# A change to a kernel

A Trainium2 kernel in raw Bass. Each change is traced through the code before it is run; then its result is given, and at the end why.

## The inputs

From the reference program:

~~~python
D_MODEL = 2048
BATCH = 1
SEQ = 256
DEPTH = 1
MEM_LEN = 256
EPS = 1e-6
POOL_WINDOWS = (2, 4, 8, 16)
POOL_GROUP_DIM = D_MODEL // 8
POOL_DIM = POOL_GROUP_DIM * len(POOL_WINDOWS)
HGRN_DK = 128
HGRN_DV = 128
HGRN_HEADS = D_MODEL // 256
HGRN_DIM = HGRN_HEADS * HGRN_DK
MIX_DIM = POOL_DIM + HGRN_DIM
IN_DIM = POOL_DIM + 4 * HGRN_DIM
CHUNK = 64
XATTN_HEADS = 4
XATTN_HEAD_DIM = D_MODEL // XATTN_HEADS
N_GROUPS = 4
EXPERTS_PER_GROUP = 4
N_EXPERTS = N_GROUPS * EXPERTS_PER_GROUP
TOP_K_INNER = 2
D_EXPERT = D_MODEL // 4
DEPTH_2 = 2
MIX_A = D_MODEL
MIX_B = D_MODEL
MIX = MIX_A + MIX_B
H_A = 8
DV_A = MIX_A // H_A
DK_A = DV_A // 2
QK_A = H_A * DK_A
H_B = 8
DB = MIX_B // H_B
CONV_W = 4
LRU_C = 8.0
SEG_SIZES = [2 * QK_A, MIX_A, MIX_A, MIX_A, H_A, H_A, MIX_B, MIX_B]
SPLIT_AT = [int(s) for s in np.cumsum(SEG_SIZES)[:-1]]
N_IN = int(sum(SEG_SIZES))
_drawn_inputs = setup_inputs
def setup_inputs(seed=0):
    out = dict(first_inputs(seed))
    for name, value in second_inputs(seed + 1).items():
        if name != "x":
            out[name + "_2"] = value
    return out
def setup_inputs(seed=0):
    import zlib
    import numpy as np
    out = dict(_drawn_inputs(seed))
    spreads = {}
    factors = {'norm_xattn': 3.342,
     'norm_mem': 5.196,
     'norm_ffn': 2.679,
     'i_bias_2': 49.152,
     'head_norm_g_2': 4.895,
     'b_a_2': 64.0,
     'b_x_2': 38.924,
     'final_g_2': 8.478}
    for name, (base, spread) in spreads.items():
        noise = np.random.default_rng([zlib.crc32(name.encode()), seed]).standard_normal(out[name].shape)
        drawn = base * np.exp(spread * noise) if base else spread * noise
        out[name] = __import__('jax').numpy.asarray(drawn.astype(out[name].dtype))
    for name, factor in factors.items():
        out[name] = (out[name] * factor).astype(out[name].dtype)
    return out
~~~

## The kernel

This version passes the check below. Parts that the changes do not touch are left out, as marked.

~~~python
from contextlib import ExitStack
import concourse.bass as bass
from concourse import mybir
ALU = mybir.AluOpType
ACT = mybir.ActivationFunctionType
AX = mybir.AxisListType
F32 = mybir.dt.float32
F32R = mybir.dt.float32r
I32 = mybir.dt.int32
U8 = mybir.dt.uint8
P = 128
S = 256
TT = S // P
D = 2048
KT = D // P
EPS = 1e-6
COLS = 512
HEADS = 8
DK = 128
XHEADS = 4
XD = D // XHEADS
GROUPS = 4
PER_GROUP = 4
EXPERTS = GROUPS * PER_GROUP
# ... lines 25 to 29 left out
CHUNKS = 4
HALVES = 2 * CHUNKS
HSLOTS = 4
RAW_FREE = HALVES
# ... lines 34 to 39 left out
        self.eng, self.sem, self.n = eng, sem, 0
# ... lines 41 to 44 left out
    def wait(self):
        self.eng.wait_ge(self.sem, self.n)
def vec_table():
    rows, tiles, at = {}, [], 0
    def put(name, n):
        nonlocal at
        rows[name] = (len(tiles), at)
# ... lines 52 to 56 left out
    at = 0
    for l in range(LAYERS):
# ... lines 59 to 61 left out
        at = 0
# ... lines 63 to 65 left out
        at = 0
    return rows, tiles
def program(nc, t, out):
    with ExitStack() as ctx:
        def sb(name, shape, dt=F32):
            return ctx.enter_context(nc.sbuf_tensor(name, shape, dt))
        def sem(name):
            return ctx.enter_context(nc.semaphore(name))
        raw = sb("raw", [P, CHUNKS, 4, COLS])
        w_hi = sb("w_hi", [P, HSLOTS, 2, COLS], F32R)
        w_lo = sb("w_lo", [P, HSLOTS, 2, COLS], F32R)
# ... lines 77 to 82 left out
        SC = sb("scratch", [P, 13584])
# ... lines 84 to 86 left out
        pick_r = w_few[:].rearrange("p w c -> p (w c)")[:, 0:TT * S].rearrange("p (t c) -> p t c", t=TT)
# ... lines 88 to 90 left out
        def few_rows(k, parts):
            at = P * (k // 4) + 8 * (k % 4)
# ... lines 93 to 100 left out
        pairs = ctx.enter_context(nc.psum_tensor("pairs", [P, 2, TT, COLS], F32))
        misc = ctx.enter_context(nc.psum_tensor("misc", [P, 4, 512], F32))
# ... lines 103 to 107 left out
        def tiny(n):
            at = small_at[0]
# ... lines 110 to 114 left out
        rstd = tiny(4).rearrange("p (e t) -> p e t", t=TT)
# ... lines 116 to 127 left out
        comb = tiny(TT * GROUPS * (PER_GROUP + 1)).rearrange("p (t g e) -> p t g e", t=TT, g=GROUPS)
# ... lines 129 to 144 left out
        rt_l = tiny(40).rearrange("p (t c) -> p t c", t=TT)
        rt_rank = tiny(4)
        rt_m, rt_m2, rt_m3, rt_dm, rt_w, rt_w1, rt_w2, rt_pg = (tiny(2) for _ in range(8))
# ... lines 148 to 153 stand in the diff
                n *= s
            ap = SC[:, at:at + n]
            if len(shape) == 2:
                return ap.rearrange("p (a b) -> p a b", a=shape[0])
            if len(shape) == 3:
                return ap.rearrange("p (a b c) -> p a b c", a=shape[0], b=shape[1])
            return ap
# ... lines 161 to 174 left out
        X = xf[:, 2048:4096].rearrange("p (h t) -> p h t", h=HEADS)
# ... lines 176 to 191 left out
        x_rows = rounded("x_rows_high", 8208, [P, TT, KT, P])
        x_rows_lo = rounded("x_rows_low", 2048, [P, TT, KT, P])
# ... lines 194 to 198 left out
        gain_b = sc(6160, D)
# ... lines 200 to 208 left out
        rank_row = sc(12976, 16)
        start_f = sc(12996, GROUPS)
        start_i = SC[:, 13000:13000 + GROUPS].bitcast(I32)
        sorted_at = sc(13004, TT)
        win_hi = rounded("win_high", 8320, [P, KT, P])
        win_lo = rounded("win_low", 8320 + KT * P, [P, KT, P])
        crowded = SC[:, 12994:12995].bitcast(I32)
        fullest = sc(12995, 1)
        qm = sc(0, HEADS, S)
        km = sc(2048, HEADS, S)
        XP = sc(4096, 4, S + CONV_W - 1)
# ... lines 220 to 238 left out
        last = [sc(at, TT, COLS) for at in (0, 4096, 5136, 6160)]
# ... lines 240 to 246 left out
        landed = [sem(f"landed{i}") for i in range(CHUNKS)]
        hi_done = sem("hi_done")
        lo_done = sem("lo_done")
        used = sem("used")
        pair_read = [sem(f"pair_read{i}") for i in range(2)]
        act_s = sem("act_s")
        dve_s = sem("dve_s")
# ... lines 254 to 308 left out
        att_o = sem("att_o")
# ... lines 310 to 312 left out
        x_rows_ok = sem("x_rows_ok")
        rt_mm = sem("rt_mm")
        rt_x = sem("rt_x")
        rt_e = sem("rt_e")
        comb_ok = sem("comb_ok")
        slots_in = sem("slots_in")
        group_ok = sem("group_ok")
        rank_mm = sem("rank_mm")
        crowd_ok = sem("crowd_ok")
        part_hi = sem("part_hi")
        part_lo = sem("part_lo")
        x_rows_low_ok = sem("x_rows_low_ok")
        pick_ok = sem("pick_ok")
        picked = sem("picked")
        pick_hi = sem("pick_hi")
        pick_lo = sem("pick_lo")
# ... lines 329 to 338 left out
        gain_in = sem("gain_in")
# ... lines 340 to 385 left out
        decay_rows = sem("decay_rows")
        inv_ok = sem("inv_ok")
# ... lines 388 to 393 stand in the diff
            eng.wait_ge(pair_read[u % 2], u // 2 + PAIR_FREE + 1)
        def finished(eng, h):
            eng.wait_ge(used, h + HALF_FREE)
# ... lines 397 to 399 left out
        for l in (None, 0, 1):
            for name in (("norm_mix", "norm_xattn", "norm_mem", "norm_ffn", "pool_scale", "lb0", "lb1",
# ... lines 402 to 404 left out
                tile, at = rows_at[name]
# ... lines 406 to 409 left out
        def row_source(name):
# ... lines 411 to 417 left out
            src = {"qk_conv": "qk_conv_2", "lru_conv": "lru_conv_w_2", "norm": "norm_g_2",
# ... lines 419 to 423 left out
        def col(name, n=0):
            tile, at = rows_at[name]
            return vecs[:, tile, at + n:at + n + 1]
        def cols(name, n):
            tile, at = rows_at[name]
            return vecs[:, tile, at:at + n]
        at_u, at_h, U, H = 0, 0, {}, {}
# ... lines 431 to 435 left out
        for name, n in (("u", 2), ("f", 2), ("q", 2), ("i", 2), ("g", 2), ("mk", 4), ("mv", 4),
                        ("wout", 4), ("wq", 4), ("wo", 4), ("moe", 48)):
            stage(name, n)
        UNITS_G = 3 * PER_GROUP
        E0 = 2 * PER_GROUP
        def moe_u(g, i):
# ... lines 442 to 447 stand in the diff
            for name, n in (("lru", 8), ("qk", 4), ("wb", 4), ("voz", 12), ("wa", 4 + l)):
                stage(f"{name}{l}", n)
# ... lines 450 to 454 left out
        w_down = t["w_down"][0].rearrange("e (c p) n -> p e c n", p=P)
# ... lines 456 to 459 left out
        def _(sp):
            def chunk(c, count, src):
                sp.wait_ge(hi_done, count)
                sp.wait_ge(lo_done, count)
                sp.dma_start(raw[:, c:c + 1] if len(src.shape) == 4 else raw[:, c], src).then_inc(landed[c], 16)
# ... lines 465 to 478 left out
            for name, (tile, at, n) in ROW_LOADS.items():
                if name != "norm_mix":
                    sp.dma_start(row_stage[at:at + n, tile, :], row_source(name)).then_inc(in_rows, 16)
# ... lines 482 to 504 left out
            for j in range(XHEADS):
                units(H["wq"] + j * HALVES, 1, wq, j * COLS)
                for i in range(2):
                    sp.wait_ge(kv_out[i], 16 * XHEADS)
                if j == 0:
                    sp.wait_ge(pw_mm, 1)
                if j >= 2:
                    sp.wait_ge(att_o, j - 1)
                sp.dma_start(kh[:, j % 2], kT_dram[j]).then_inc(kv_in[j % 2], 16)
                sp.dma_start(vh[:, j % 2], v_dram[j]).then_inc(kv_in[j % 2], 16)
            units(H["wo"], 2, wo, 0)
            sp.wait_ge(att_o, XHEADS)
# ... lines 517 to 535 stand in the diff
                sp.dma_start(w_if, w_in2[l][:, :, IG2:IG2 + 16]).then_inc(wif_in, 16)
                for j in range(4):
                    units(H[f"lru{l}"] + 2 * j * HALVES, 1, w_in2[l], XB2 + j * COLS)
                    for c in range(CHUNKS):
# ... lines 540 to 560 left out
                for j in range(4):
# ... lines 562 to 564 left out
                    sp.dma_start(Dm[:, :, 0:S], both.to_broadcast([P, 2, S])).then_inc(decay_rows, 16)
                    sp.dma_start(Dm[:, :, S:S + P], both[:, :, P:S].to_broadcast([P, 2, P])).then_inc(decay_rows, 16)
                    for r, first in enumerate((V2, O2, ZA2)):
                        units(H[f"voz{l}"] + (3 * j + r) * HALVES, 1, w_in2[l], first + j * COLS)
                if l == LAYERS - 1:
                    sp.wait_ge(bc_mm, 4 * LAYERS)
                    sp.dma_start(gain_e, t["final_g_2"].rearrange("(a d) -> a d", a=1)
                                 .to_broadcast([P, D])).then_inc(gain_in, 16)
# ... lines 573 to 576 left out
            for T in range(TT):
                for c in (0, 2, 1, 3):
# ... lines 579 to 582 left out
                    sp.dma_start(result[:, T, c * COLS:(c + 1) * COLS], last[c][:, T, :]).then_inc(stored, 16)
            sp.wait_ge(stored, 16 * 4 * TT)
        @block.tensor
        def _(pe):
            nc.tensor.sem_inc(used, HALF_FREE)
# ... lines 588 to 603 left out
            def mm_features(r, hi, lo, k, s, q, last):
                for f in range(4):
# ... lines 606 to 609 left out
                    nc.tensor.matmul(o, w_hi[:, s, q, fs], lo[:, k, :], start=False, stop=False,
                                     skip_group_check=True)
                    m = nc.tensor.matmul(o, w_lo[:, s, q, fs], hi[:, k, :], start=False, stop=last,
                                         skip_group_check=True)
# ... lines 614 to 822 left out
            last = XHEADS - 1
# ... lines 824 to 828 left out
            def route_lo(k):
                for T in range(TT):
                    m = nc.tensor.matmul(pairs[:, 0, 0, T * 40:T * 40 + 20], b_lo[:, k, T * P:(T + 1) * P],
                                         w_rout[:, 0, k, :], start=False, stop=k == KT - 1,
                                         skip_group_check=True)
# ... lines 834 to 872 left out
            def ranks():
                pe.wait_ge(group_ok, 1)
                one = ones[:, 0:P]
                both = rt_og.rearrange("p t c -> p (t c)")
                nc.tensor.matmul(misc[:, 1, 0:8], upto, both, start=True, stop=False, skip_group_check=True)
# ... lines 878 to 902 stand in the diff
                    return mm_tokens(r, hi, lo, k, s, q, last, tiles=tiles)
                def mm_window(r, hi, lo, k, s, q, last):
                    for T in range(tiles):
                        o = pairs[:, r, T, :]
                        h, l = (z[:, k, T * P:(T + 1) * P] for z in ((hi, lo) if T else (win_hi, win_lo)))
                        nc.tensor.matmul(o, h, w_hi[:, s, q, :], start=k == 0, stop=False)
# ... lines 909 to 911 left out
                def turn_pick(g):
                    pe.wait_ge(comb_ok, 1)
                    pe.wait_ge(pick_ok, g + 1)
                    pe.wait_ge(pick_lo, 4 + g)
                    if g:
                        pe.wait_ge(hid_lo, PER_GROUP * g)
                    for s in range(tiles):
                        for T in range(TT):
                            nc.tensor.matmul(misc[:, 0, s * (PER_GROUP + 1):(s + 1) * (PER_GROUP + 1)],
                                             pick[:, T, s * P:(s + 1) * P], comb[:, T, g, :],
                                             start=T == 0, stop=T == TT - 1)
                    for s in range(tiles):
                        for T in range(TT):
                            m = nc.tensor.transpose(misc[:, 1, s * S + T * P:s * S + (T + 1) * P],
                                                    pick[:, T, s * P:(s + 1) * P], ident[:])
                    m.then_inc(place_mm, 1)
                def turn_hidden(g, i):
                    pe.wait_ge(hid_ok, PER_GROUP * g + i + 1)
# ... lines 930 to 932 left out
                    else:
                        pe.wait_ge(hid_lo, PER_GROUP * g + i)
# ... lines 935 to 940 left out
                def spread_y(g, n):
# ... lines 942 to 945 left out
                    for T in range(TT):
                        for s in range(tiles):
                            at = place[:, s, T * P:(T + 1) * P]
# ... lines 949 to 952 left out
                for g in range(GROUPS):
                    for i in range(PER_GROUP):
                        for r in range(2):
                            n = 2 * i + r
                            hooks, need = {}, {}
                            if n == 0:
                                need = {0: (pick_lo, 4 + g)}
                                if g == 0:
                                    need = {2 * c: (pick_lo, c + 1) for c in range(4)}
                                if g:
                                    hooks[3] = lambda: spread_y(g - 1, 3)
                                    hooks[6] = lambda: turn_pick(g)
                                else:
# ... lines 966 to 972 stand in the diff
                                 need=need, hooks=hooks)
                    for n in range(4):
# ... lines 975 to 980 left out
                        if g == GROUPS - 1 and n:
                            hooks[7] = lambda: turn_sum(4, n - 1, "moe")
                        unit(pc(moe_u(g, E0 + n)), moe_h(g, E0 + n), n % 2, mm_slots, b_hi, b_lo,
                             need=need, hooks=hooks)
                unit(pc(U["lru0"]), H["lru0"], 0, mm_features, a_hi, a_lo, need=ready(4),
                     hooks={1: lambda: spread_y(GROUPS - 1, 3), 3: lambda: turn_sum(4, 3, "moe")})
# ... lines 987 to 994 stand in the diff
                experts(TT)
            with pe.Else():
# ... lines 997 to 1116 left out
        def _(pool):
# ... lines 1118 to 1141 left out
            for j in range(2):
# ... lines 1143 to 1145 left out
                for gg in range(2):
                    wdw = POOL_WINDOWS[2 * j + gg]
                    uu = u_sb[:, 2 * gg:2 * gg + 2, :]
                    src, dst, s = uu, win_a, 1
                    while s < wdw:
# ... lines 1151 to 1154 left out
                        src, dst, s = dst, (win_b if dst is win_a else win_a), 2 * s
# ... lines 1156 to 1165 left out
            for l in range(2, LEVELS):
# ... lines 1167 to 1171 left out
                g.tensor_tensor(Xv[:, :, 0, :], av[:, :, 0, B - 1:B].to_broadcast([P, n, B]),
                                av[:, :, 0, :], ALU.subtract).then_inc(sub_p, 1)
                pool.wait_ge(lvl_exp, l)
                g.tensor_tensor(Xv[:, :, 0, :], Xv[:, :, 0, :], kv[:, :, 0, :],
                                ALU.mult).then_inc(mul_p, 1)
            pool.wait_ge(o_ss, 1)
# ... lines 1178 to 1183 stand in the diff
            for l in range(LAYERS):
                if l:
# ... lines 1186 to 1197 left out
        def _(act):
            a = nc.scalar
            step = Steps(act, act_s)
            act.dma_start(row_stage[0:16, 0, :], row_source("norm_mix")).then_inc(in_gain, 16)
# ... lines 1202 to 1215 stand in the diff
            def read(ins, u):
                ins.then_inc(pair_read[u % 2], 1)
            def done(u_name, n, h=None):
                finished(act, H[u_name] + (n + 1) * HALVES)
            def squares_of(src, j, event=None, to=sq_part):
# ... lines 1221 to 1311 left out
            def stage_kv(n):
# ... lines 1313 to 1319 left out
                src = bank4(u) if n < 4 else pairs[:, u % 2]
# ... lines 1321 to 1419 left out
            def hidden_hi(g, i):
                act.wait_ge(hid_mm, PER_GROUP * g + i + 1)
                a.activation(b_hi[:, 4 * i:4 * i + 4, :].rearrange("p k t -> p (k t)"),
                             misc[:, 0:2].rearrange("p b c -> p (b c)"), ACT.Copy).then_inc(hid_hi, 1)
            def window_hi(g):
                act.wait_ge(comb_ok, 1)
                act.wait_ge(pick_hi, 4)
                act.wait_ge(picked, 4)
                finished(act, moe_h(g - 1, E0))
                first = nc.values_load(start_i[0:1, g:g + 1], engines=[act.engine], min_val=0, max_val=P)
                a.activation(win_hi[:], a_hi[:, :, bass.ds(first, P)].bitcast(F32), ACT.Copy)\
                 .then_inc(pick_hi, 1)
            def gathered_hi(c):
                act.wait_ge(picked, c + 1)
                for k in range(4):
                    m = a.activation(a_hi[:, 4 * c + k, :],
                                     misc[:, gather_bank(c) + k // 2, (k % 2) * S:(k % 2 + 1) * S],
                                     ACT.Identity, scale=ffn_gain[:, 4 * c + k:4 * c + k + 1])
                m.then_inc(pick_hi, 1)
# ... lines 1439 to 1444 left out
            def y_copy(g, n):
# ... lines 1446 to 1448 left out
                a.activation(y_hi_r[:], pairs[:, n % 2], ACT.Copy).then_inc(y_hi_ok, 1)
            run(2)
            act.wait_ge(rt_x, 1)
# ... lines 1452 to 1457 stand in the diff
                for i in range(PER_GROUP):
                    if i == 0:
# ... lines 1460 to 1471 stand in the diff
                for n in range(4):
                    if n == 0:
# ... lines 1474 to 1483 left out
            def lru_unit(l, m_):
# ... lines 1485 to 1494 left out
                def x_low(T):
                    if T == 0:
                        act.wait_ge(var_ok, 4)
                        act.wait_ge(x_added, 4 * (GROUPS - 1) + 3)
# ... lines 1499 to 1508 left out
                def x_top():
                    act.wait_ge(x_added, 4 * GROUPS)
# ... lines 1511 to 1688 left out
            def tile_scale(T):
                act.wait_ge(rstd_ok, 8 + T)
                act.wait_ge(last_g, 4 + T)
                for c in range(2, 4):
                    a.activation(last[c][:, T, :], last[c][:, T, :], ACT.Identity,
                                 scale=rstd[:, (7 + T) % 2, T:T + 1]).then_inc(last_a, 1)
# ... lines 1695 to 1698 left out
        def _(dve):
            v = nc.vector
            step = Steps(dve, dve_s)
            v.sem_inc(hi_done, RAW_FREE)
            v.sem_inc(lo_done, RAW_FREE)
# ... lines 1704 to 1716 stand in the diff
                dve.wait_ge(n_hi, n + 1)
                for k in range(4):
                    m = v.scalar_tensor_tensor(
                        dst_lo[:, 4 * c + k, :], misc[:, turn_bank(n) + k // 2, (k % 2) * S:(k % 2 + 1) * S],
                        col(gain, 4 * c + k), dst_hi[:, 4 * c + k, :].bitcast(F32), ALU.mult, ALU.subtract)
                m.then_inc(n_lo, 1)
            def variance(event):
# ... lines 1724 to 1726 left out
                v.tensor_scalar(var, var, 1.0 / D, EPS, ALU.mult, ALU.add).then_inc(var_ok, 1)
# ... lines 1728 to 1734 left out
            def windows():
# ... lines 1736 to 1740 left out
                v.reciprocal(inv[:, :, 0:16], inv[:, :, 0:16]).then_inc(inv_ok, 1)
# ... lines 1742 to 1746 left out
            def rows_copy():
                dve.wait_ge(rows_t, 2)
                for i, n in enumerate(row_tiles):
                    first = 0 if i else 16
# ... lines 1751 to 1760 left out
            def lam_more():
                dve.wait_ge(lam_a, 1)
                v.tensor_scalar(lam_t[2], lam_t[1], 1.0, None, ALU.add).then_inc(lam_d, 1)
            def lam_end():
# ... lines 1765 to 1767 left out
                step(v.tensor_scalar(y_, y_, -1.0, None, ALU.add)); step.wait()
                dve.wait_ge(lb_sig, 1)
                step(v.tensor_scalar(t4, y_, 0.0, None, ALU.is_equal)); step.wait()
                step(v.tensor_tensor(y_, y_, t4, ALU.add)); step.wait()
                step(v.reciprocal(y_, y_)); step.wait()
# ... lines 1773 to 1790 left out
            def by_row_x(dst, name, j):
                u = U[name] + j
                finished(dve, H[name] + (j + 1) * HALVES)
                src = pairs[:, u % 2].rearrange("p t c -> p (t c)").rearrange("p (f t) -> p f t", f=4)
# ... lines 1795 to 1939 left out
            def add_unit(name, j):
# ... lines 1941 to 1943 left out
                v.tensor_tensor(xs, pairs[:, u % 2], xs, ALU.add).then_inc(pair_read[u % 2], 1)
# ... lines 1945 to 1957 left out
            def few_low():
                dve.wait_ge(few_hi, 1)
                v.tensor_tensor(w_rout[:, 1], w_rt, w_rout[:, 0].bitcast(F32), ALU.subtract)                 .then_inc(few_lo, 1)
# ... lines 1961 to 1986 left out
            def by_row_low(j):
                dve.wait_ge(x_rows_ok, j + 1)
                for T in range(TT):
                    part = slice(32 * j, 32 * j + 32)
                    m = v.tensor_tensor(x_rows_lo[:, T, :, part],
                                        x[:, T, j * COLS:(j + 1) * COLS].rearrange("p (f k) -> p k f", k=KT),
                                        x_rows[:, T, :, part].bitcast(F32), ALU.subtract)
                m.then_inc(x_rows_low_ok, 1)
            for j in range(3):
                run(3); add_unit("wo", j); run(2); split_lo(3, j, b_hi, b_lo, "norm_ffn"); run(2)
                by_row_low(j); run(1)
# ... lines 1998 to 2003 stand in the diff
            add_unit("wo", 3)
            for k in range(4):
# ... lines 2006 to 2009 left out
                m = v.scalar_tensor_tensor(
                    b_lo[:, 12 + k, :], misc[:, turn_bank(15) + k // 2, (k % 2) * S:(k % 2 + 1) * S],
                    col("norm_ffn", 12 + k), b_hi[:, 12 + k, :].bitcast(F32), ALU.mult, ALU.subtract)
# ... lines 2013 to 2019 stand in the diff
            def b4(ap):
                return ap.to_broadcast([P, TT, 4])
            b4_rank = rt_rank.unsqueeze(1).to_broadcast([P, TT, 4])
            gl, el = rt_l[:, :, 0:4], rt_l[:, :, 4:20]
            rs = rstd[:, 1, :].unsqueeze(2)
            def first_max(dst, src, m):
                s1(v.tensor_tensor(dst, src, b4(m.unsqueeze(2)), ALU.is_equal))
                s1(v.tensor_tensor(dst, dst, b4_rank, ALU.mult))
# ... lines 2028 to 2041 stand in the diff
                s1(v.tensor_tensor(rt_t, b4_rank, b4(rt_m2.unsqueeze(2)), ALU.is_lt))
                v.tensor_tensor(rt_below, rt_t[:, 0, :], rt_t[:, 1, :], ALU.add).then_inc(group_ok, 1)
                variance(3)
            def group_weights():
                dve.wait_ge(rstd_ok, 4)
                s1(v.tensor_tensor(rt_gd, gl, b4(rt_m.unsqueeze(2)), ALU.subtract))
# ... lines 2048 to 2064 stand in the diff
                v.tensor_copy(start_i, start_f)
                s1(v.tensor_tensor(slot_of, rank_row[:, 0:8].rearrange("p (t e) -> p t e", t=TT), at,
                                   ALU.subtract))
                s1(v.tensor_tensor(slot_of, slot_of, rt_og, ALU.mult))
# ... lines 2069 to 2110 stand in the diff
                    for half_at, of in ((0, slot_of), (P, slot_past)):
                        m = v.tensor_scalar(pick_r[:, T, half_at:half_at + P], slot_f[:, half_at:half_at + P],
                                            of[:, T, g:g + 1], None, ALU.is_equal)
                m.then_inc(pick_ok, 1)
            def window_lo(g):
                dve.wait_ge(pick_lo, 4)
                dve.wait_ge(pick_hi, 4 + g)
                finished(dve, moe_h(g - 1, E0))
                first = nc.values_load(start_i[0:1, g:g + 1], engines=[dve.engine], min_val=0, max_val=P)
                v.tensor_copy(win_lo[:], a_lo[:, :, bass.ds(first, P)].bitcast(F32)).then_inc(pick_lo, 1)
            def gathered_lo(c):
                dve.wait_ge(pick_hi, c + 1)
                for k in range(4):
                    m = v.scalar_tensor_tensor(
                        a_lo[:, 4 * c + k, :],
                        misc[:, gather_bank(c) + k // 2, (k % 2) * S:(k % 2 + 1) * S],
                        ffn_gain[:, 4 * c + k:4 * c + k + 1], a_hi[:, 4 * c + k, :].bitcast(F32), ALU.mult,
                        ALU.subtract)
                m.then_inc(pick_lo, 1)
            def comb_copy(g):
                dve.wait_ge(place_mm, g + 1)
                v.tensor_copy(comb_slot.rearrange("p t e -> p (t e)"), misc[:, 0, 0:TT * (PER_GROUP + 1)])\
                 .then_inc(slot_comb, 1)
# ... lines 2134 to 2147 left out
            def hidden_lo(g, i):
                dve.wait_ge(hid_hi, PER_GROUP * g + i + 1)
                v.tensor_tensor(b_lo[:, 4 * i:4 * i + 4, :].rearrange("p k t -> p (k t)"),
                                misc[:, 0:2].rearrange("p b c -> p (b c)"),
                                b_hi[:, 4 * i:4 * i + 4, :].bitcast(F32).rearrange("p k t -> p (k t)"),
                                ALU.subtract).then_inc(hid_lo, 1)
# ... lines 2154 to 2157 left out
            def add_spread(g, n):
                dve.wait_ge(spread, 4 * g + n + 1)
                xs = x[:, :, n * COLS:(n + 1) * COLS]
                v.tensor_tensor(xs, misc[:, 2:4], xs, ALU.add).then_inc(x_added, 1)
            group_choice()
            slots()
# ... lines 2164 to 2172 stand in the diff
                        if g:
# ... lines 2174 to 2185 stand in the diff
                        run(8)
                for n in range(4):
                    if n == 0:
# ... lines 2189 to 2198 left out
            def scale_rows(r, gain, loads, tiles=range(TT)):
                dve.wait_ge(gain_in, 16 * loads)
# ... lines 2201 to 2206 left out
            def gained(j):
                dve.wait_ge(gain_in, 16)
                dve.wait_ge(x_added, 4 * (GROUPS - 1) + j + 1)
# ... lines 2210 to 2212 left out
            def final_variance():
# ... lines 2214 to 2216 left out
                v.tensor_scalar(var, var, 1.0 / D, EPS, ALU.mult, ALU.add).then_inc(var_ok, 1)
            def gained_variance():
# ... lines 2219 to 2227 left out
                v.tensor_scalar(var, var, 1.0 / D, EPS, ALU.mult, ALU.add).then_inc(var_ok, 1)
# ... lines 2229 to 2276 left out
            def conv_tile(l, i, f):
                src = XP[:, f, :]
# ... lines 2279 to 2335 left out
                def s1(ins):
                    step(ins)
                    step.wait()
# ... lines 2339 to 2368 left out
                def s1(ins):
                    step(ins)
                    step.wait()
# ... lines 2372 to 2424 left out
            for l in range(LAYERS):
                for m_ in range(16):
# ... lines 2427 to 2448 left out
                    if m_ <= 7 and m_ % 2 == 1 or 9 <= m_ <= 12:
                        i = m_ // 2 if m_ <= 7 else m_ - 5
                        at = 6 if i == 0 else 4 if i <= 4 else 3
# ... lines 2452 to 2553 left out
~~~

## The check

Each version is built for the chip and then run in the instruction-level simulator with its race detector on. The run must end, and the outputs must be finite and agree with the reference within bounds. A version can fail by a data race, a semaphore race, a deadlock, NaN or inf, wrong values, a read of memory that it has not written, or a refusal by the build. The simulator fills memory that was never written with NaN and refuses most reads of bytes that still belong to an earlier tile. The race detector takes semaphore waits and drains, with what follows from them, as order. Queue order serves between TensorE's matmuls and transposes, except in the row-tile case below; on another engine it does not order a compute instruction's write after an earlier compute instruction's read, whatever the distance. It also counts as data races, when nothing orders them, two engines on one PSUM bank and 32-partition quadrant, reads included; two matmuls from different row tiles of one tiling mode into one bank and quadrant; and two Pool instructions in which different Q7 cores both read or both write the same 16 partitions, the cores being counted from each operand's start partition. A wait on an engine's compute instruction covers its earlier compute instructions. Most reads of SBUF or PSUM bytes last written under another tensor's name are refused, padding included.

## Change 1, to the kernel above

~~~diff
--- before.py
+++ after.py
@@ -148,6 +148,7 @@
         rt_gd, rt_ge, rt_og, rt_sel, rt_t, rt_o1, rt_o2 = (
             tiny(8).rearrange("p (t c) -> p t c", t=TT) for _ in range(7))
         rt_below = rt_o2[:, 0, :]
+        rt_by = SC[:, 13488:13488 + TT * EXPERTS].rearrange("p (t g e) -> p t g e", t=TT, g=GROUPS)
         def sc(at, *shape):
             n = 1
             for s in shape:
@@ -388,6 +389,7 @@
         win_done = sem("win_done")
         xp_zero = sem("xp_zero")
         vx_ones = sem("vx_ones")
+        landed.append(sem("landed_fifth"))
         def turn_bank(n):
             return 0 if n // 4 == 4 else 2 * (n % 2)
         def copied(eng, u):
@@ -442,6 +444,38 @@
             return U["moe"] + UNITS_G * g + i
         def moe_h(g, i):
             return H["moe"] + HALVES * (UNITS_G * g + i)
+        FIFTH_LOADS = 36
+        at_slot = []
+        for n in range(CHUNKS * 48):
+            if n % 5 == 4 and n < 5 * FIFTH_LOADS:
+                at_slot.append(CHUNKS)
+            else:
+                at_slot.append((n - min((n + 1) // 5, FIFTH_LOADS)) % CHUNKS)
+        FEWER_LOADS = FIFTH_LOADS // CHUNKS
+        def chunk_place(h):
+            n = h // 2 - CHUNKS * U["moe"]
+            if 0 <= n < len(at_slot):
+                return at_slot[n]
+            return h // 2 % CHUNKS
+        def chunk_loads(h):
+            u, n = h // HALVES, h // 2 - CHUNKS * U["moe"]
+            if n < 0:
+                return u + 1
+            if n >= len(at_slot):
+                return u + 1 - FEWER_LOADS
+            before = 0 if at_slot[n] == CHUNKS else U["moe"]
+            return before + at_slot[:n + 1].count(at_slot[n])
+        def chunk_before(h):
+            n, at = h // 2 - CHUNKS * U["moe"], chunk_place(h)
+            if n >= len(at_slot):
+                return h - HALVES
+            for b in range(n - 1, -1, -1):
+                if at_slot[b] == at:
+                    return h - 2 * (n - b)
+            return -1 if at == CHUNKS else HALVES * (U["moe"] - 1) + 2 * at
+        def landing(h):
+            at = chunk_place(h)
+            return sc(6160, 4, COLS) if at == CHUNKS else raw[:, at]
         def gather_bank(c):
             return 2 * (c % 2)
         for l in range(LAYERS):
@@ -517,19 +551,29 @@
             sp.dma_start(w_rt[:, :, 0:4], rowview(t["router_group"][0])).then_inc(rt_in, 16)
             sp.dma_start(w_rt[:, :, 4:20], rowview(t["router_expert"][0])).then_inc(rt_in, 16)
             sp.dma_start(ffn_gain, t["norm_ffn"][0].rearrange("(p k) -> p k", p=P)).then_inc(rt_in, 16)
-            sp.dma_start(gain_b, t["norm_final"].rearrange("(a d) -> a d", a=1)
-                         .to_broadcast([P, D])).then_inc(gain_in, 16)
             units(H["wo"] + 2 * HALVES, 2, wo, 2 * COLS)
+            def expert_chunk(h, src):
+                last = chunk_before(h)
+                if last >= 0:
+                    sp.wait_ge(hi_done, RAW_FREE + last + 2)
+                    sp.wait_ge(lo_done, RAW_FREE + last + 2)
+                else:
+                    sp.wait_ge(att_o, XHEADS)
+                sp.dma_start(landing(h), src).then_inc(landed[chunk_place(h)], 16)
             for g in range(GROUPS):
                 for i in range(PER_GROUP):
                     e = PER_GROUP * g + i
                     for r, ww in enumerate((w_gate, w_up)):
                         for c in range(CHUNKS):
-                            chunk(c, moe_h(g, 2 * i + r) + 2 * c + 2, ww[:, e, 4 * c:4 * c + 4, :])
+                            expert_chunk(moe_h(g, 2 * i + r) + 2 * c, ww[:, e, 4 * c:4 * c + 4, :])
                 for n in range(4):
                     for c in range(CHUNKS):
-                        chunk(c, moe_h(g, E0 + n) + 2 * c + 2,
-                              w_down[:, PER_GROUP * g + c, :, n * COLS:(n + 1) * COLS])
+                        expert_chunk(moe_h(g, E0 + n) + 2 * c,
+                                     w_down[:, PER_GROUP * g + c, :, n * COLS:(n + 1) * COLS])
+                    if g == GROUPS - 1 and n == 2:
+                        sp.wait_ge(lo_done, RAW_FREE + H["moe"] + 2 * (5 * FIFTH_LOADS - 1) + 2)
+                        sp.dma_start(gain_b, t["norm_final"].rearrange("(a d) -> a d", a=1)
+                                     .to_broadcast([P, D])).then_inc(gain_in, 16)
             for l in range(LAYERS):
                 if l:
                     sp.wait_ge(mh_lo, 4 * l)
@@ -878,25 +922,24 @@
                 nc.tensor.matmul(misc[:, 1, 4:20].rearrange("p (t c) -> p t c", t=2)[:, :, 0:4], one,
                                  rt_og[:, 0:1, :].to_broadcast([P, 2, 4]), start=False, stop=False,
                                  skip_group_check=True)
-                nc.tensor.matmul(misc[:, 1, 12:16], one, rt_og[:, 1, :], start=False, stop=False,
-                                 skip_group_check=True)
                 pe.wait_ge(group_ok, 2)
                 nc.tensor.matmul(misc[:, 1, 0:12].rearrange("p (t c) -> p t c", t=3), one,
-                                 rt_below.unsqueeze(1).to_broadcast([P, 3, 4]), start=False, stop=True,
+                                 rt_below.unsqueeze(1).to_broadcast([P, 3, 4]), start=False, stop=False,
                                  skip_group_check=True).then_inc(rank_mm, 1)
+                nc.tensor.matmul(misc[:, 1, 12:16], one, rt_og[:, 1, :], start=False, stop=True,
+                                 skip_group_check=True).then_inc(rank_mm, 1)
+            def gather_part(c, rows, first):
+                for k in range(4):
+                    o = misc[:, gather_bank(c) + k // 2, (k % 2) * S:(k % 2 + 1) * S]
+                    for T in range(TT):
+                        m = nc.tensor.matmul(o, rows[:, T, 4 * c + k, :], pick_r[:, T, :],
+                                             start=first and k % 2 == 0 and T == 0,
+                                             stop=not first and T == TT - 1, skip_group_check=True)
+                return m
             def gather(c):
-                if c >= 2:
-                    pe.wait_ge(pick_lo, c - 1)
-                for rows, first, last in ((x_rows, True, False), (x_rows_lo, False, True)):
-                    if c == 0:
-                        pe.wait_ge(x_rows_ok if first else x_rows_low_ok, 4)
-                    for k in range(4):
-                        o = misc[:, gather_bank(c) + k // 2, (k % 2) * S:(k % 2 + 1) * S]
-                        for T in range(TT):
-                            m = nc.tensor.matmul(o, rows[:, T, 4 * c + k, :], pick_r[:, T, :],
-                                                 start=first and k % 2 == 0 and T == 0,
-                                                 stop=last and T == TT - 1, skip_group_check=True)
-                m.then_inc(picked, 1)
+                pe.wait_ge(pick_lo, c - 1)
+                gather_part(c, x_rows, True)
+                gather_part(c, x_rows_lo, False).then_inc(picked, 1)
             pc = pair_count
             def experts(tiles):
                 def mm_slots(r, hi, lo, k, s, q, last):
@@ -966,7 +1009,7 @@
                                     hooks[0] = lambda: gather(2)
                                     hooks[2] = lambda: gather(3)
                             elif g == 0 and n == 1:
-                                hooks[0] = lambda: turn_pick(0)
+                                hooks[2] = lambda: turn_pick(0)
                             elif r == 0:
                                 hooks[2] = lambda: turn_hidden(g, i - 1)
                             unit(pc(moe_u(g, n)), moe_h(g, n), r, mm_window if g else mm_slots, a_hi, a_lo,
@@ -987,8 +1030,13 @@
             route_last()
             ranks()
             pe.wait_ge(pick_ok, 1)
+            pe.wait_ge(x_rows_ok, 4)
+            pe.wait_ge(rank_mm, 2)
             for c in range(2):
-                gather(c)
+                gather_part(c, x_rows, True)
+            pe.wait_ge(x_rows_low_ok, 4)
+            for c in range(2):
+                gather_part(c, x_rows_lo, False).then_inc(picked, 1)
             pe.wait_ge(crowd_ok, 1)
             many = nc.values_load(crowded[0:1, 0:1], engines=[pe.engine], min_val=0, max_val=P)
             with pe.If(many):
@@ -1178,6 +1226,13 @@
             g.tensor_tensor(rs16, ss16, neg_half.to_broadcast([P, 16]), ALU.pow).then_inc(o_rs, 1)
             power(2)
             g.iota(slot_i, pattern=[[1, S]], base=1, channel_multiplier=0).then_inc(slots_in, 1)
+            pool.wait_ge(x_rows_ok, 4)
+            pool.wait_ge(x_rows_low_ok, 3)
+            for T in range(TT):
+                m = g.tensor_tensor(x_rows_lo[:, T, :, 96:128],
+                                    x[:, T, 3 * COLS:4 * COLS].rearrange("p (f k) -> p k f", k=KT),
+                                    x_rows[:, T, :, 96:128].bitcast(F32), ALU.subtract)
+            m.then_inc(x_rows_low_ok, 1)
             power(3)
             power(4)
             power(5)
@@ -1202,14 +1257,13 @@
             state = [0]
             def run(n):
                 for _ in range(n):
-                    h = state[0]
-                    half(h + 1, 16 * (h // HALVES + 1), h % HALVES)
+                    half(state[0])
                     state[0] += 1
-            def half(count, load, i):
-                if i % 2 == 0:
-                    act.wait_ge(landed[i // 2], load)
-                act.wait_ge(used, count)
-                a.activation(w_hi[:, i % HSLOTS], raw[:, i // 2, 2 * (i % 2):2 * (i % 2) + 2, :],
+            def half(h):
+                if h % 2 == 0:
+                    act.wait_ge(landed[chunk_place(h)], 16 * chunk_loads(h))
+                act.wait_ge(used, h + 1)
+                a.activation(w_hi[:, h % HSLOTS], landing(h)[:, 2 * (h % 2):2 * (h % 2) + 2, :],
                              ACT.Copy).then_inc(hi_done, 1)
             def bank4(u):
                 return pairs[:, u % 2].rearrange("p t c -> p (t c)").rearrange("p (f t) -> p f t", f=4)
@@ -1452,6 +1506,7 @@
             a.activation(rt_ge, rt_gd, ACT.Exp).then_inc(rt_e, 1)
             for c in range(2):
                 gathered_hi(c)
+            run(1)
             act.wait_ge(rt_x, 2)
             a.activation(rt_w, rt_dm, ACT.Exp).then_inc(rt_e, 1)
             for g in range(GROUPS):
@@ -1460,12 +1515,13 @@
                         if g:
                             run(3); y_copy(g - 1, 3); run(5)
                         else:
-                            run(1); gathered_hi(2); run(1); gathered_hi(3); run(2)
+                            gathered_hi(2); run(1); gathered_hi(3); run(2)
                     else:
                         run(6); hidden_hi(g, i - 1); run(2)
-                    run(3)
+                    before = 3 if g or i else 5
+                    run(before)
                     silu_gate(g, i)
-                    run(2)
+                    run(5 - before)
                     if i == 0:
                         place_copy(g)
                     run(3)
@@ -1704,13 +1760,13 @@
             for r in range(2):
                 v.sem_inc(pair_read[r], PAIR_FREE)
             state = [0]
-            def half(count, i):
-                dve.wait_ge(hi_done, count)
-                v.tensor_tensor(w_lo[:, i % HSLOTS], raw[:, i // 2, 2 * (i % 2):2 * (i % 2) + 2, :],
-                                w_hi[:, i % HSLOTS].bitcast(F32), ALU.subtract).then_inc(lo_done, 1)
+            def half(h):
+                dve.wait_ge(hi_done, RAW_FREE + h + 1)
+                v.tensor_tensor(w_lo[:, h % HSLOTS], landing(h)[:, 2 * (h % 2):2 * (h % 2) + 2, :],
+                                w_hi[:, h % HSLOTS].bitcast(F32), ALU.subtract).then_inc(lo_done, 1)
             def run(n):
                 for _ in range(n):
-                    half(RAW_FREE + state[0] + 1, state[0] % HALVES)
+                    half(state[0])
                     state[0] += 1
             def split_lo(N, c, dst_hi, dst_lo, gain):
                 n = 4 * N + c
@@ -1998,6 +2054,8 @@
                 if j == 1:
                     few_low()
             dve.wait_ge(slots_in, 1)
+            for i in range(4):
+                v.memset(rt_rank[:, i:i + 1], float(4 - i))
             v.tensor_copy(slot_f, slot_i)
             v.tensor_scalar(upto, causal[:], -0.5, None, ALU.is_ge)
             run(2)
@@ -2013,7 +2071,6 @@
                 if k == 1:
                     m.then_inc(part_lo, 1)
             m.then_inc(n_lo, 1)
-            by_row_low(3)
             def s1(ins):
                 step(ins)
                 step.wait()
@@ -2028,14 +2085,9 @@
                 s1(v.tensor_reduce(rt_m2, dst, AX.X, ALU.max))
                 s1(v.tensor_tensor(dst, dst, b4(rt_m2.unsqueeze(2)), ALU.is_equal))
             def group_choice():
-                for i in range(4):
-                    m = v.memset(rt_rank[:, i:i + 1], float(4 - i))
-                step(m)
-                step.wait()
                 dve.wait_ge(rt_mm, 1)
-                r2 = pairs[:, 0, 0, 0:80].rearrange("p (t w c) -> p t w c", t=TT, w=2)
-                s1(v.tensor_copy(rt_l, r2[:, :, 0, :]))
-                s1(v.tensor_tensor(rt_l, r2[:, :, 1, :], rt_l, ALU.add))
+                s1(v.tensor_reduce(rt_l, pairs[:, 0, 0, 0:80].rearrange("p (t w c) -> p t c w", t=TT, w=2),
+                                   AX.X, ALU.add))
                 s1(v.tensor_reduce(rt_m, gl, AX.X, ALU.max))
                 first_max(rt_og, gl, rt_m)
                 v.sem_inc(group_ok, 1)
@@ -2048,17 +2100,18 @@
                 v.tensor_tensor(rt_gd, rt_gd, rs.to_broadcast([P, TT, 4]), ALU.mult).then_inc(rt_x, 1)
             def slots():
                 dve.wait_ge(rank_mm, 1)
-                s1(v.tensor_copy(rank_row, misc[:, 1, 0:16]))
-                step(v.tensor_tensor(rt_sel, rank_row[:, 0:8].rearrange("p (t e) -> p t e", t=TT), rt_og,
+                step(v.tensor_tensor(rt_sel, misc[:, 1, 0:8].rearrange("p (t e) -> p t e", t=TT), rt_og,
                                      ALU.mult))
-                s1(v.tensor_reduce(fullest, rank_row[:, 12:16], AX.X, ALU.max))
-                step(v.tensor_reduce(sorted_at, rt_sel, AX.X, ALU.add))
-                v.tensor_scalar(crowded, fullest, -float(P), 0.0, ALU.add, ALU.max)\
-                 .then_inc(crowd_ok, 1)
                 step.wait()
+                s1(v.tensor_reduce(sorted_at, rt_sel, AX.X, ALU.add))
                 for T in range(TT):
                     m = v.tensor_scalar(pick_r[:, T, :], slot_f, sorted_at[:, T:T + 1], None, ALU.is_equal)
                 m.then_inc(pick_ok, 1)
+                dve.wait_ge(rank_mm, 2)
+                s1(v.tensor_copy(rank_row, misc[:, 1, 0:16]))
+                s1(v.tensor_reduce(fullest, rank_row[:, 12:16], AX.X, ALU.max))
+                v.tensor_scalar(crowded, fullest, -float(P), 0.0, ALU.add, ALU.max)\
+                 .then_inc(crowd_ok, 1)
             def group_slots():
                 at = start_f.unsqueeze(1).to_broadcast([P, TT, GROUPS])
                 s1(v.tensor_scalar(start_f, rank_row[:, 8:12], float(P), None, ALU.min))
@@ -2069,42 +2122,32 @@
                 s1(v.tensor_scalar(slot_past, slot_of, float(P), None, ALU.is_gt))
                 step(v.tensor_tensor(slot_past, slot_past,
                                      rank_row[:, 0:8].rearrange("p (t e) -> p t e", t=TT), ALU.mult))
+            og_wide = rt_og.unsqueeze(3).to_broadcast([P, TT, GROUPS, PER_GROUP])
             def expert_choice():
-                s1(v.tensor_tensor(rt_l, rt_l, rs.to_broadcast([P, TT, 20]), ALU.mult))
-                for g in range(4):
-                    o = rt_og[:, :, g:g + 1].to_broadcast([P, TT, 4])
-                    if g == 0:
-                        s1(v.tensor_tensor(rt_sel, el[:, :, 0:4], o, ALU.mult))
-                    else:
-                        s1(v.tensor_tensor(rt_t, el[:, :, 4 * g:4 * g + 4], o, ALU.mult))
-                        s1(v.tensor_tensor(rt_sel, rt_sel, rt_t, ALU.add))
+                s1(v.tensor_tensor(rt_by, el.rearrange("p t (g e) -> p t g e", g=GROUPS), og_wide, ALU.mult))
+                s1(v.tensor_reduce(rt_sel, rt_by.rearrange("p t g e -> p t e g"), AX.X, ALU.add))
                 s1(v.tensor_reduce(rt_m, rt_sel, AX.X, ALU.max))
                 first_max(rt_o1, rt_sel, rt_m)
-                s1(v.tensor_scalar(rt_t, rt_o1, -1.0, 1.0, ALU.mult, ALU.add))
-                s1(v.tensor_tensor(rt_sel, rt_sel, rt_t, ALU.mult))
-                s1(v.tensor_scalar(rt_t, rt_o1, -3e38, None, ALU.mult))
-                s1(v.tensor_tensor(rt_sel, rt_sel, rt_t, ALU.add))
+            def other_logit():
+                s1(v.scalar_tensor_tensor(rt_sel, rt_o1, -3e38, rt_sel, ALU.mult, ALU.add))
                 s1(v.tensor_reduce(rt_m3, rt_sel, AX.X, ALU.max))
-                v.tensor_tensor(rt_dm, rt_m3, rt_m, ALU.subtract).then_inc(rt_x, 1)
+                s1(v.tensor_tensor(rt_dm, rt_m3, rt_m, ALU.subtract))
+                v.tensor_tensor(rt_dm, rt_dm, rstd[:, 1, :], ALU.mult).then_inc(rt_x, 1)
             def second_choice():
                 first_max(rt_o2, rt_sel, rt_m3)
                 dve.wait_ge(rt_e, 2)
                 s1(v.tensor_reduce(rt_pg, rt_ge, AX.X, ALU.add))
+                s1(v.scalar_tensor_tensor(rt_pg, rt_w, 1.0, rt_pg, ALU.add, ALU.mult))
                 s1(v.reciprocal(rt_pg, rt_pg))
-                s1(v.tensor_tensor(rt_pg, rt_pg, rstd[:, 1, :], ALU.mult))
+                s1(v.tensor_tensor(rt_w1, rt_pg, rstd[:, 1, :], ALU.mult))
+                s1(v.tensor_tensor(rt_w2, rt_w1, rt_w, ALU.mult))
             def combine():
-                s1(v.tensor_scalar(rt_w1, rt_w, 1.0, None, ALU.add))
-                s1(v.reciprocal(rt_w1, rt_w1))
-                s1(v.tensor_tensor(rt_w1, rt_w1, rt_pg, ALU.mult))
-                s1(v.tensor_tensor(rt_w2, rt_w1, rt_w, ALU.mult))
                 s1(v.tensor_tensor(rt_o1, rt_o1, b4(rt_w1.unsqueeze(2)), ALU.mult))
                 s1(v.tensor_tensor(rt_o2, rt_o2, b4(rt_w2.unsqueeze(2)), ALU.mult))
                 s1(v.tensor_tensor(rt_o1, rt_o1, rt_o2, ALU.add))
                 v.tensor_copy(comb[:, :, :, 4], rs.to_broadcast([P, TT, 4]))
-                for g in range(4):
-                    m = v.tensor_tensor(comb[:, :, g, 0:4], rt_o1,
-                                        rt_og[:, :, g:g + 1].to_broadcast([P, TT, 4]), ALU.mult)
-                m.then_inc(comb_ok, 1)
+                v.tensor_tensor(comb[:, :, :, 0:4], rt_o1.unsqueeze(2).to_broadcast([P, TT, GROUPS, PER_GROUP]),
+                                og_wide, ALU.mult).then_inc(comb_ok, 1)
             def choose(g):
                 dve.wait_ge(place_mm, g)
                 for T in range(TT):
@@ -2164,9 +2207,10 @@
             group_weights()
             run(1)
             expert_choice()
-            run(1)
             gathered_lo(0)
             gathered_lo(1)
+            run(1)
+            other_logit()
             for g in range(GROUPS):
                 for i in range(PER_GROUP):
                     if i == 0:
@@ -2174,12 +2218,14 @@
                             run(3); y_low(g - 1, 3); run(4)
                             add_spread(g - 1, 3); run(1)
                         else:
-                            run(1); gathered_lo(2); second_choice(); run(1); gathered_lo(3); run(2)
-                            combine(); group_slots()
+                            second_choice(); gathered_lo(2); run(2); combine(); gathered_lo(3); run(2)
                     else:
                         run(3); hidden(g, i - 1); run(4); hidden_lo(g, i - 1); run(1)
                     if i == 0:
-                        run(2 if g else 1); comb_copy(g); run(6 if g else 7)
+                        run(2 if g else 4); comb_copy(g)
+                        if g == 0:
+                            group_slots()
+                        run(6 if g else 4)
                     elif i == 2 and g < GROUPS - 1:
                         run(4); choose(g + 1); run(4)
                     else:
~~~

### Trace

1. The diff, hunk by hunk.
- `rt_by`: scratch columns 13488 to 13520 of 13584.
- `landed_fifth`: a fifth landing semaphore.
- `at_slot`, `chunk_place`, `chunk_loads`, `chunk_before`, `landing`: 36 of 192 expert chunks land in scratch 6160 to 8208.
- SP: `expert_chunk` replaces `chunk` for the experts; the `gain_b` load moves behind the loads of g=3, n=2.
- `ranks`: the matmul into `misc[:, 1, 12:16]` moves last; `rank_mm` now gets two increments.
- `gather_part`/`gather`: `misc` banks 0 to 3, high and low parts split.
- `turn_pick(0)`: hook 0 to hook 2.
- PE before the If: waits `x_rows_ok`, `rank_mm` 2, `x_rows_low_ok`.
- Pool: writes `x_rows_lo[..., 96:128]`; DVE drops `by_row_low(3)`.
- ACT and DVE: `half(h)` uses `landing`; the runs are rearranged.
- DVE: earlier `rt_rank` memsets, `rt_l` by one reduce, `slots` reordered, shorter expert choice, weights and `comb`.

2. Do the fifth-buffer counts close? n=0..3 give places 0..3, n=4 gives 4, n=5 gives (5-1)%4=0, n=9 gives 4. Middle: n=94 is place 4, n=95 gives (95-19)%4=0. n=179 is the last in place 4; n=180 gives (180-36)%4=0; n=191 gives 155%4=3. The four old places get 156/4=39 loads each instead of 48, so `FEWER_LOADS = 9` matches. The first unit afterwards, u=U["moe"]+48, waits for U+40 loads, which is U+39 plus its own. Closed.

3. Are overwrites in those places guarded? For n=180, `chunk_before` finds b=175 (175-35=140, place 0) and returns h-10. SP waits for `RAW_FREE + last + 2`, and half h completes at `RAW_FREE + h + 1`, so both halves of the old chunk are read by ACT and DVE. For n=0..3 the result is the previous unit's chunk. For n=4 the result is -1 and the guard is `sp.wait_ge(att_o, XHEADS)`. The old `gain_b` DMA wrote the same 2048 columns at this point of SP's program. Some scratch users are left out, but x_rows_low ends at 2048+4096=6144 and x_rows_high starts at 8208, so neither is touched.

4. Can the late `gain_b` load deadlock or race? It waits for `lo_done` of chunk 179, the last user of place 4; each low split waited for its high split, so both readers are covered. SP issues it after chunk 187, which needs chunk 183, the end of unit 45. `gained(0)` needs `x_added` 13. DVE enters the experts four halves ahead: the new g=0, i=0 runs add to 2+2+4+4=12, where later pairs of units run 16. If the hidden down iterations keep the printed 3, 4, 1 pattern, unit 45 is split but for its last half before `add_spread(3, 0)`. Lines 2189 to 2198 are left out, so this is not fully closed; nothing printed forms a cycle.

5. `ranks`. The first matmul has `start=True` on columns 0:8 of `misc` bank 1; the next adds at 4:8 and writes 12:16; the `rt_below` one adds at 0:8 and writes 8:12. The last adds `rt_og[:, 1, :]` at 12:16. The sums are unchanged, since only the first matmul clears bits. What of the increments? The code is now
`...rt_below... stop=False, ...).then_inc(rank_mm, 1)`
`nc.tensor.matmul(misc[:, 1, 12:16], one, rt_og[:, 1, :], ...).then_inc(rank_mm, 1)`.
No wait stands between the two matmuls.

6. What does DVE do at value 1? `dve.wait_ge(rank_mm, 1)`, then `v.tensor_tensor(rt_sel, misc[:, 1, 0:8]..., rt_og, ALU.mult)`. `misc` is [P, 4, 512] in fp32, one 2 KiB bank per middle index. Columns 0:8 and 12:16 are disjoint bytes, but they share bank 1 and all four quadrants. Could a wait order the pair? The value 1 covers the `rt_below` matmul and those before it, not the one behind it. PE does not wait for DVE before issuing that one. The Trainium skill's PSUM page says that a TensorE write and a VectorE read of one bank and quadrant collide even at disjoint columns. This pair is unordered: a race.

7. Is the remaining read of bank 1 ordered before the gather? DVE in `slots` now does the `pick_r` compares, `m.then_inc(pick_ok, 1)`, `dve.wait_ge(rank_mm, 2)`, and then `v.tensor_copy(rank_row, misc[:, 1, 0:16])`. PE does `wait_ge(pick_ok, 1)`, `wait_ge(x_rows_ok, 4)`, `wait_ge(rank_mm, 2)`, and then `gather_part(0, x_rows, True)`. `gather_bank(0)` is 0, so k=2 writes `misc[:, 1, 0:256]` with `start=True`. `rank_mm` 2 is PE's own count and says nothing about DVE's copy. In the old order the copy stood before the compares and was completed by `s1`, so `pick_ok` covered it. Now PE can overwrite the same bytes before or during the copy: a second race, and on a late copy wrong group counts as well. `x_rows_ok` is raised for the x rows and does not cover a DVE copy after `pick_ok`.

8. Does `crowd_ok` rescue step 7? PE waits for it only after both high and low gather parts, so it comes too late.

9. Pool's new split. It waits for `x_rows_ok` 4 and `x_rows_low_ok` 3, then raises the fourth count. DVE supplies counts 1 to 3, so the wait has only one meaning. The operands are all in SBUF and start at partition 0, so each core stays on its own 16 partitions. `slots_in` is raised before these waits, so DVE's `dve.wait_ge(slots_in, 1)` does not depend on them. PE waits for `x_rows_low_ok` 4 before the low gathers. Closed.

10. The new routing arithmetic. `rt_l` reduces the two 20-column parts, which is the earlier sum. `rt_by` is written by the product and read after `s1` by its reduce. Selecting on raw logits preserves order, as rstd is positive, and `rt_dm` is scaled before the exponential. `rt_pg` becomes rstd-free 1/((1+w)·sum); `rt_w1` restores rstd and `rt_w2` multiplies by w, the same weights. `rt_rank` is memset before `run(2)` and, in `group_choice`, before several `s1` waits that precede its first read. Each wait covers the earlier DVE instructions. Closed.

11. `run(1)` on ACT before `act.wait_ge(rt_x, 2)` and DVE's `other_logit` after `gathered_lo(1)`: DVE's gathered parts need `pick_hi` 1 and 2, which ACT raises before that wait. No cycle. PE's `gather(2)` waits for `pick_lo` 1, raised by `gathered_lo(0)`, before it reuses banks 0 and 1. Closed.

12. Weighing. The index arithmetic and new operands hold as far as printed. Two unordered accesses remain, both on `misc` bank 1. The first met is DVE's read after `rank_mm` 1 against the trailing `misc[:, 1, 12:16]` matmul; next comes the `rank_row` copy against the first gather. No wait orders either pair on any schedule. Wrong values would be a possible consequence of the second, but the race detector should report the race first. The forecast is a data race by PSUM bank conflict.

Verdict before the run: it fails with a data race (chance of passing: 3 in 100).

### Result

The version failed with a data race.

~~~text
PsumBankConflict: PSUM bank conflict (core 0): DVE READ(misc) and the earlier PE WRITE(misc) both use PSUM bank 5, partitions 0-31, and nothing orders them: the earlier instruction is PE instruction #4668 and engine DVE is only synchronized with PE instructions through #4667.
Prior Instruction I-6974 :  PE Matmult out=[dt.float32@misc_set+524:[[2048, 128], [1, 4]]] in=[dt.float32@small_set+575:[[704, 128], [1, 4]], dt.float32@ones_set:[[256, 128], [1, 128]]] start_tensor_calc=False stop_tensor_calc=True tile_size=(128, 128) tile_position=(0, 0)  update:S[rank_mm]++1
Current Instruction I-30427 : DVE TensorTensor wait:S[rank_mm]>=1 out=[dt.float32@small_set+579:[[704, 128], [1, 8]]] in=[dt.float32@misc_set+512:[[2048, 128], [1, 8]], dt.float32@small_set+571:[[704, 128], [1, 8]]] op=AluOpType.mult  update:S[dve_s]++1
~~~

## Why change 1 failed

Another version passed the same check. Against the failing version:

~~~diff
--- before.py
+++ after.py
@@ -919,15 +919,15 @@
                 one = ones[:, 0:P]
                 both = rt_og.rearrange("p t c -> p (t c)")
                 nc.tensor.matmul(misc[:, 1, 0:8], upto, both, start=True, stop=False, skip_group_check=True)
-                nc.tensor.matmul(misc[:, 1, 4:20].rearrange("p (t c) -> p t c", t=2)[:, :, 0:4], one,
-                                 rt_og[:, 0:1, :].to_broadcast([P, 2, 4]), start=False, stop=False,
+                nc.tensor.matmul(misc[:, 1, 4:8], one, rt_og[:, 0, :], start=False, stop=False,
                                  skip_group_check=True)
                 pe.wait_ge(group_ok, 2)
                 nc.tensor.matmul(misc[:, 1, 0:12].rearrange("p (t c) -> p t c", t=3), one,
-                                 rt_below.unsqueeze(1).to_broadcast([P, 3, 4]), start=False, stop=False,
+                                 rt_below.unsqueeze(1).to_broadcast([P, 3, 4]), start=False, stop=True,
                                  skip_group_check=True).then_inc(rank_mm, 1)
-                nc.tensor.matmul(misc[:, 1, 12:16], one, rt_og[:, 1, :], start=False, stop=True,
-                                 skip_group_check=True).then_inc(rank_mm, 1)
+                for T in range(TT):
+                    m = nc.tensor.matmul(pairs[:, 1, 1, 0:4], one, rt_og[:, T, :], start=T == 0, stop=T == 1)
+                m.then_inc(rank_mm, 1)
             def gather_part(c, rows, first):
                 for k in range(4):
                     o = misc[:, gather_bank(c) + k // 2, (k % 2) * S:(k % 2 + 1) * S]
@@ -2102,14 +2102,13 @@
                 dve.wait_ge(rank_mm, 1)
                 step(v.tensor_tensor(rt_sel, misc[:, 1, 0:8].rearrange("p (t e) -> p t e", t=TT), rt_og,
                                      ALU.mult))
-                step.wait()
+                s1(v.tensor_copy(rank_row[:, 0:12], misc[:, 1, 0:12]))
                 s1(v.tensor_reduce(sorted_at, rt_sel, AX.X, ALU.add))
                 for T in range(TT):
                     m = v.tensor_scalar(pick_r[:, T, :], slot_f, sorted_at[:, T:T + 1], None, ALU.is_equal)
                 m.then_inc(pick_ok, 1)
                 dve.wait_ge(rank_mm, 2)
-                s1(v.tensor_copy(rank_row, misc[:, 1, 0:16]))
-                s1(v.tensor_reduce(fullest, rank_row[:, 12:16], AX.X, ALU.max))
+                s1(v.tensor_reduce(fullest, pairs[:, 1, 1, 0:4], AX.X, ALU.max))
                 v.tensor_scalar(crowded, fullest, -float(P), 0.0, ALU.add, ALU.max)\
                  .then_inc(crowd_ok, 1)
             def group_slots():
~~~

The cause is the split `rank_mm` count in `ranks()`. The `rt_below` matmul now carries the first `.then_inc(rank_mm, 1)`. The matmul into `misc[:, 1, 12:16]` follows with no wait between them and carries the second. DVE's `dve.wait_ge(rank_mm, 1)` therefore covers PE only through #4667, while `v.tensor_tensor(rt_sel, misc[:, 1, 0:8]...)` reads the bank that #4668 writes. `pairs` takes four banks, so `misc` index 1 is bank 5. The output offset 524 is 512 + 12 and the read starts at 512: disjoint bytes in one bank and the same quadrants.

Before the change the 12:16 matmul came ahead of the only `rank_mm` increment, so `rank_mm` 1 covered every write.

The rule is in the check and in the PSUM skill page: a TensorE write and a VectorE read of one bank and quadrant collide, even at disjoint columns. The page gives status 1004 and mostly wrong read data when they overlap, so the hazard holds on a chip; whether these two short accesses would meet is not run.

The repair cures it: the count of both token tiles goes to `pairs[:, 1, 1, 0:4]`, so no `misc` write in `ranks()` follows the first increment, and the next ones, in the gathers, wait for `pick_ok`. DVE reads that bank only after `rank_mm` 2.

The trace in hindsight. The forecast was right. Step 6 decided it, resting on step 5's finding that no wait stands between the two matmuls; the message names exactly that pair. The recount agrees: 39 loads per old place, `last` equal to h-10 for n=180, scratch ending at 6144, `x_added` 13.

Step 7's second race, the `rank_row` copy against `gather_part(0, x_rows, True)`, follows from the printed lines, but the run stopped earlier, so it is not run. The passing version does not have it: the copy of columns 0:12 stands before `pick_ok` and is completed by `s1`.

Step 4 rested partly on left-out lines. The passing version keeps the fifth landing place and the late `gain_b` load, so steps 2 to 4 stand in the simulator.

To carry over. When a completion count is split so that a reader can start sooner, list every later write of the producer to the same PSUM bank and quadrant, not only to the bytes read. Also check that a bank read moved behind an increment is still covered by what the bank's next writer waits for.
